# A change to a kernel

A Trainium2 kernel in Tile for eight cores. Each change is traced through the code before it is run; then its result is given, and at the end why.

## The inputs

From the reference program:

~~~python
D_MODEL = 1024
BATCH = 1
SEQ = 256
DEPTH = 2
GRID_W = 64
CTX_LEN = 256
HEAD_DIM = 64
ATT_Q_HEADS = 8
ATT_KV_HEADS = 2
ATT_WINDOW = 128
ATT_BLOCK = 128
RET_HEADS = 4
RET_CHUNK = 128
RET_K_SCALE = HEAD_DIM ** -0.5
CONV_CH = 256
CONV_WIDTH = 31
ROPE_BASE = 10000.0
ROPE_FREQS = HEAD_DIM // 4
D_ATT = ATT_Q_HEADS * HEAD_DIM
D_RET = RET_HEADS * HEAD_DIM
D_MIX = D_ATT + D_RET + CONV_CH
ATT_KV_W = ATT_KV_HEADS * HEAD_DIM
C_ATT_K = 0
C_ATT_V = C_ATT_K + ATT_KV_W
C_RET_K = C_ATT_V + ATT_KV_W
C_RET_V = C_RET_K + D_RET
KV_COLS = C_RET_V + D_RET
C_ATT_Q = KV_COLS
C_RET_Q = C_ATT_Q + D_ATT
C_RET_G = C_RET_Q + D_RET
C_CONV = C_RET_G + D_RET
IN_COLS = C_CONV + 2 * CONV_CH
D_FF = 2816
N_EXPERTS = 8
TOP_K = 2
D_FF_EXPERT = 3584
N_DENSE = (DEPTH + 1) // 2
N_MOE = DEPTH // 2
EPS = 1e-6
NEG_INF = -1e30
kernel_name = 'hybrid_parallel_heads_dit_block'
~~~

The reference program's inputs, by name, type and shape, before any split over the cores:

~~~text
x: bfloat16 [1, 256, 1024]
c: bfloat16 [1, 1024]
ctx: bfloat16 [1, 256, 1024]
c_ctx: bfloat16 [1024]
ada_w: bfloat16 [2, 1024, 6144]
ada_b: bfloat16 [2, 6144]
norm1_w: bfloat16 [2, 1024]
norm2_w: bfloat16 [2, 1024]
w_in: bfloat16 [2, 1024, 2304]
w_out: bfloat16 [2, 1024, 1024]
q_norm_w: bfloat16 [2, 64]
k_norm_w: bfloat16 [2, 64]
attn_sink: bfloat16 [2, 8]
ret_decay_f: bfloat16 [2, 4]
ret_decay_b: bfloat16 [2, 4]
ret_gn_w: bfloat16 [2, 256]
conv_w: bfloat16 [2, 31, 256]
conv_b: bfloat16 [2, 256]
conv_ln_w: bfloat16 [2, 256]
conv_ln_b: bfloat16 [2, 256]
ffn_w_gate: bfloat16 [1, 1024, 2816]
ffn_w_up: bfloat16 [1, 1024, 2816]
ffn_w_down: bfloat16 [1, 2816, 1024]
router_w: bfloat16 [1, 1024, 8]
moe_w_gate: bfloat16 [1, 8, 1024, 3584]
moe_w_up: bfloat16 [1, 8, 1024, 3584]
moe_w_down: bfloat16 [1, 8, 3584, 1024]
~~~

## The kernel

This version passes the check below. Parts that the changes do not touch are left out, as marked.

~~~python
import math
import numpy as np
import ml_dtypes
import concourse.bass as bass
import concourse.tile as tile
from concourse import mybir
F32, F16, BF, I32, U32 = mybir.dt.float32, mybir.dt.float16, mybir.dt.bfloat16, mybir.dt.int32, mybir.dt.uint32
ALU = mybir.AluOpType
ACT = mybir.ActivationFunctionType
AX = mybir.AxisListType
R8 = ("core_a", "core_b", "hbm")
GROUP = [list(range(8))]
# ... lines 13 to 68 left out
def kernel(tc, ins, outs):
# ... lines 70 to 89 left out
    def load(out, in_, after=None):
# ... lines 91 to 109 left out
        inflight.append((r.ins.name, cost))
# ... lines 111 to 122 left out
    with ExitStack() as stk:
# ... lines 124 to 128 left out
        mp = mid.enter_context(tc.sbuf_pool(name="mp", bufs=1))
# ... lines 130 to 150 left out
        dec = cp.tile([128, 6], BF, name="dec")
# ... lines 152 to 167 left out
        g.dma_start(dec[:, 0:2], ins["ret_decay_f"][:, 0:1].rearrange("l a -> a l").to_broadcast([128, 2]))
        g.dma_start(dec[:, 2:4], ins["ret_decay_b"][:, 0:1].rearrange("l a -> a l").to_broadcast([128, 2]))
        g.dma_start(dec[:, 4:6], ins["attn_sink"][:, 0:1].rearrange("l a -> a l").to_broadcast([128, 2]))
# ... lines 171 to 183 left out
        def load_w(l, lo=0, hi=9, after=None):
# ... lines 185 to 191 left out
            for i_, (dst, src, n) in list(enumerate(segs))[lo:hi]:
                load(w[:, :, dst:dst + n],
                     ins["w_in"][l, :, bass.ds(src, n)].rearrange("(k p) c -> p k c", p=128),
                     after=sent[0] if (l, i_) == (0, 0) else after if i_ == lo else None)
            W[l] = w
        sent = []
# ... lines 198 to 214 left out
        LND = math.log(0.125 / 16.0)
        lnd = cp.tile([128, 1], F32, name="lnd")
        v.memset(lnd[:], LND)
# ... lines 218 to 240 left out
        v.tensor_scalar(cs[:], cs[:], 1.0, None, ALU.add)
# ... lines 242 to 246 left out
        def sums(st):
            junk = mp.tile([128, 1024], BF, tag="B2b", name="junk")
            junk2 = mp.tile([128, 1024], BF, tag="B2c", name="junk2")
# ... lines 250 to 260 left out
        def ada_send(ps, nt, name):
            snd = cp.tile([128, nt * 2], F32, name=f"{name}s")
            sent.append(v.tensor_copy(snd[:], ps[:, 0:2 * nt]))
# ... lines 264 to 282 left out
        for l in range(2):
            for nm, r0 in (("conv_ln_w", 16), ("conv_ln_b", 20)):
                small.append((vecs2[r0 + 2 * l:r0 + 2 * l + 2, :].rearrange("t (r p) -> t r p", p=16),
# ... lines 286 to 296 left out
        Wo = [None, None]
        def load_wo(l, tag, after=None):
            w = wtile([128, 8, 1024], BF, tag, f"Wo{l}")
            j = 0
            for lo, nt in ((768, 2), (0, 4), (512, 2)):
                view = ins["w_out"][l, lo:lo + 128 * nt, :].rearrange("(r t p) c -> t r p c", t=nt, p=16)
                for t in range(nt):
                    load(w[:, j, :], view[t], after=after if j == 1 else None)
                    j += 1
            Wo[l] = w
        load_wo(0, "g3")
        wf = wtile([128, 8 * 704 + 3 * 1024], BF, "g4", "wf")
        wfg = wf[:, 0:5632].rearrange("p (k c) -> p k c", k=8)
        wfd = wf[:, 5632:8704].rearrange("p (k c) -> p k c", k=3)
        pieces(wfg[:, :, 0:352], ins["ffn_w_gate"][0, :, :].rearrange("(k p) c -> p k c", p=128), 4)
        pieces(wfg[:, :, 352:704], ins["ffn_w_up"][0, :, :].rearrange("(k p) c -> p k c", p=128), 4)
        pieces(wfd[:, 0:2, :], ins["ffn_w_down"][0, 0:256, :].rearrange("(k p) c -> p k c", p=128), 2)
        load(wfd[0:96, 2, :], ins["ffn_w_down"][0, 256:352, :])
        load_w(1)
        def modscale(vt, wcol, sc, name):
            m = cp.tile([128, 8, 2], F32, name=name)
            v.scalar_tensor_tensor(m[:], sc, 1.0, vt[:, wcol:wcol + 8].unsqueeze(2).to_broadcast([128, 8, 2]),
                                   ALU.add, ALU.mult)
            return m
        sA1 = [None, None]
        sB1 = [None, None]
        cw4 = cp.tile([62, 128], BF, name="cw4")
        v.tensor_copy(cw4[:].rearrange("p (q c) -> p q c", q=4), cw[:].unsqueeze(1).to_broadcast([62, 4, 32]))
        bcw = bank(BF)
        pe.transpose(bcw[:, 0:62], cw4[:], identb[0:62, 0:62])
        cwT = cp.tile([128, 62], F32, name="cwT")
        v.tensor_copy(cwT[:], bcw[:, 0:62])
        dgs = [None, None]
        def make_diag(l, lo, hi, eng=None, after=None):
            if dgs[l] is None:
                dgs[l] = mp.tile([128, 31, 128], F16, tag="diag", name=f"dg{l}")
            for k in range(lo, hi):
                r = (eng or v).tensor_scalar(dgs[l][:, k, :], identh, cwT[:, l * 31 + k:l * 31 + k + 1], None, ALU.mult)
                if after is not None:
                    tc.add_manual_dep(r.ins, after.ins.name,
                                      mybir.DependencyInfo(mybir.DependencyClass.Sync, mybir.DependencyReason.DATA),
                                      reason="leave the queue to the exchanges")
        hTd = [xp.tile([128, 4, 8, 32], F16, tag=f"hT{q}", name="hTd") for q in range(2)]
        hTa = [xp.tile([128, 4, 8, 32], F16, tag=f"N{q}", name="hTa") for q in range(2)]
        rs = [cp.tile([128, 2], F32, name=f"rs{q}") for q in range(2)]
        dgr = [mp.tile([128, 2, 128], F16, name=f"dgr{q}") for q in range(2)]
        def scales(st):
            rstd(rs[st][:], ss[st][:], 1.0 / 1024, ss[st][:])
            for hf in range(2):
                v.tensor_scalar(dgr[st][:, hf, :], identh, rs[st][:, hf:hf + 1], None, ALU.mult)
        def turn(st):
            for kk in (0, 2, 1, 3):
                b_ = bank()
                pst[st][kk] = b_
                for ki in range(2):
                    for hf in range(2):
                        pe.matmul(b_[:, ki * 256 + hf * 128:ki * 256 + hf * 128 + 128],
                                  xall[st][:, hf, (2 * kk + ki) * 128:(2 * kk + ki + 1) * 128],
                                  dgr[st][:, hf, :], start=True, stop=True)
        def modulate(st, ks=(0, 4, 1, 5, 2, 6, 3, 7)):
            for k in ks:
                src = pst[st][k // 2][:, (k % 2) * 256:(k % 2) * 256 + 256].rearrange("p (r t) -> p r t", t=32)
                if k < 4:
                    v.tensor_scalar(hTd[st][:, k], src, sA1[0][:, k, st:st + 1], sB1[0][:, k, st:st + 1],
                                    ALU.mult, ALU.add)
                else:
                    s.activation(hTa[st][:, k - 4], src, ACT.Identity, bias=sB1[0][:, k, st:st + 1],
                                 scale=sA1[0][:, k, st:st + 1])
        def h0(st, k):
            return (hTd[st][:, k] if k < 4 else hTa[st][:, k - 4]).rearrange("p r t -> p (r t)")
        lg = cp.tile([128, 4], F32, name="lg")
        lt = cp.tile([128, 4], F32, name="lt")
        decf = cp.tile([128, 6], F32, name="decf")
        nsk = cp.tile([128, 2], F32, name="nsk")
# ... lines 371 to 388 stand in the diff
        def decay_ends(l):
            decay_tile(l)
            return [decay_end(l, 0), decay_end(l, 1)]
        def decay_end(l, q):
            e = mp.tile([128, 512], F32, tag=f"P{q}", name="de")
            s.activation(e[:], diff, ACT.Exp, bias=b256[:, 2 * q + l:2 * q + l + 1], scale=(lg, nlb)[q][:, l:l + 1])
            return e
        def decay_sum(l, e):
            v.tensor_tensor(D[l][:, 2:4, :].rearrange("p a i -> p (a i)"), e[0][:], e[1][:], ALU.add)
        def decay_own(l):
            t1 = mp.tile([128, 512], F32, tag="B2b", name="dt1")
            v.tensor_scalar(t1[:], diff, nlb[:, l:l + 1], None, ALU.mult)
            v.scalar_tensor_tensor(t1[:], diff, lg[:, l:l + 1], t1[:], ALU.mult, ALU.min)
            return t1
        def decay_exp(l, t1):
            s.activation(D[l][:, 0:2, :].rearrange("p a i -> p (a i)"), t1[:], ACT.Exp, bias=lnd[:])
        TA = cp.tile([128, 2, 2, 2, 64], F16, name="TA")
        TB = cp.tile([128, 2, 2, 2, 64], F16, name="TB")
        def rope_tables(l):
            w_ = qkw[:, l, :, :]
            for hf in range(2):
                v.tensor_tensor(TA[:, l, hf], w_, ropec[:, hf:hf + 1, :].to_broadcast([128, 2, 64]), ALU.mult)
                wsw = w_.rearrange("p q (a h f) -> p q a h f", a=2, h=2)
                so = TB[:, l, hf].rearrange("p q (a h f) -> p q a h f", a=2, h=2)
                sn = ropes[:, hf:hf + 1, :].to_broadcast([128, 2, 64]).rearrange("p q (a h f) -> p q a h f", a=2, h=2)
                for hh in range(2):
                    v.tensor_tensor(so[:, :, :, hh, :], wsw[:, :, :, 1 - hh, :], sn[:, :, :, hh, :], ALU.mult)
        vT2 = cp.tile([128, 28], F32, name="vT2")
        def late_vectors():
            bv2 = bank(BF)
            pe.transpose(bv2[:, 0:28], vecs2[:], identb[0:28, 0:28])
            v.tensor_copy(vT2[:], bv2[:, 0:28])
        xres = cp.tile([128, 2, 8, 32], F32, name="xres0")
        def own_tokens():
            pso = bank(BF)
            for k in range(8):
                pe.transpose(pso[:, k * 64:k * 64 + 64], xown[:, k * 128:k * 128 + 128], identb[0:64, 0:64])
# ... lines 426 to 444 stand in the diff
        modulate(1)
        mixed = []
        def mixer(l, hk, hooks):
            w = W[l]
            last = l == 1
            ns = 1 if last else 2
            N = ns * 256
            T = ns * 32
            sts = (1, 0) if not last else (0,)
            pB, pT, pA = bank(), [bank(), bank()], bank()
            def hook(name):
                if name in hooks:
                    hooks[name]()
            def proj_b(st):
                for k in range(8):
                    pe.matmul(pB[:, st * 256:st * 256 + 256], w[:, k, 384:512], hk(st, k), start=k == 0, stop=k == 7)
            def proj_t(st):
                lo = 64 if last and st else 0
                for hf in range(2):
                    for k in range(8):
                        pe.matmul(pT[st][:, hf * 256 + lo:hf * 256 + 256], hk(st, k)[:, hf * 128:hf * 128 + 128],
                                  w[:, k, lo:256], start=k == 0, stop=k == 7)
            pA2 = bank() if last else pA
            def proj_a(st):
                o = pA2[:, 0:256] if last and st else pA[:, st * 256:st * 256 + 256]
                for k in range(8):
                    pe.matmul(o, w[:, k, 256:384], hk(st, k), start=k == 0, stop=k == 7)
            eg = mp.tile([128, 512], F32, tag="eg", name="eg")
            gs = slice(64, 128)
            pad = pads[l]
            qk = mp.tile([128, 2, 2, 128], F16, tag="qk", name="qk")
            V = mp.tile([128, 2, 2, 128], F16, tag="V", name="V")
            s2 = mp.tile([128, 8], F32, tag="s2", name="s2")
            r2 = mp.tile([128, 8], F32, tag="r2", name="r2")
            pv = [pT[st][:].rearrange("p (h c) -> p h c", h=2) for st in range(2)]
            n_ = [mp.tile([128, 2, 128], F16, tag=f"n{st}", name="n_") for st in range(2)]
            t1 = mp.tile([128, 2, 128], F16, tag="rt1", name="rt1")
            t2 = mp.tile([128, 2, 128], F16, tag="rt2", name="rt2")
            qT = mp.tile([64, 512], F16, tag="qT", name="qT")
            kT = mp.tile([64, 512], F16, tag="kT", name="kT")
            rk = mp.tile([64, 512], F16, tag="rk", name="rk")
            rq = mp.tile([64, 512], F16, tag="rq", name="rq")
            SD = [mp.tile([128, 4, 256], F16, tag="SD", name="SD"), mp.tile([128, 2, 256], F16, tag="SDc", name="SDc")]
            sg = mp.tile([128, 512], F16, tag="sg", name="sg")
            def gate(steps=False):
                def run():
                    s.activation(eg[gs, 0:N], pB[gs, 0:N], ACT.Exp, scale=-1.0)
                    yield
                    s.activation(eg[gs, 0:N], eg[gs, 0:N], ACT.Ln, bias=1.0)
                    yield
                    s.activation(eg[gs, 0:N], eg[gs, 0:N], ACT.Exp, scale=-1.0)
                if steps:
                    return run()
                list(run())
            def conv_in():
                for q in range(2 * ns):
                    st, hf = q // 2, q % 2
                    lo, hi = hf * 128 - 15, hf * 128 + 143
                    a, b = max(lo, 0), min(hi, 256)
                    v.tensor_tensor(pad[q * 32:q * 32 + 32, a - lo:b - lo], pB[0:32, st * 256 + a:st * 256 + b],
                                    eg[96:128, st * 256 + a:st * 256 + b], ALU.mult)
            def gated():
                v.tensor_tensor(sg[64:96, 0:N], eg[64:96, 0:N], pB[64:96, 0:N], ALU.mult)
            def squares(st):
                sq = mp.tile([128, 2, 128], F16, tag=f"sq{st}", name="sq")
                s.activation(sq[:], pv[st][:, :, 0:128], ACT.Square, scale=0.0625)
                v.reduce_sum(s2[:, 4 * st:4 * st + 4], sq[:].rearrange("p h (q d) -> p (h q) d", q=2), axis=AX.X)
            def rms(lo, hi):
                rstd(r2[:, lo:hi], s2[:, lo:hi], 4.0, s2[:, lo:hi])
            def normed(st):
                rb = r2[:, 4 * st:4 * st + 4].rearrange("p (h q) -> p h q", h=2).unsqueeze(3).to_broadcast([128, 2, 2, 64])
                v.tensor_tensor(n_[st][:].rearrange("p h (q d) -> p h q d", q=2),
                                pv[st][:, :, 0:128].rearrange("p h (q d) -> p h q d", q=2), rb, ALU.mult)
            def turned(st):
                if st == 1:
                    v.tensor_tensor(qk[:, 1], n_[1][:], qkw[:, l].rearrange("p q d -> p (q d)").unsqueeze(1).to_broadcast([128, 2, 128]), ALU.mult)
                else:
# ... lines 522 to 527 left out
                    v.tensor_tensor(qk[:, 0], t1[:], t2[:], ALU.add)
# ... lines 529 to 546 left out
            def context_turn():
# ... lines 548 to 551 left out
                v.tensor_scalar(nm[:, 0:2], mx[:, 0:2], -0.125, nsk[:, l:l + 1], ALU.mult, ALU.min)
                warm(2)
            own = []
            def own_scores():
                for hf in range(2):
                    b_ = bank()
                    own.append(b_)
                    off = 128 if hf == 0 else 0
                    pe.matmul(b_[:, 0:256], qT[:, hf * 128:hf * 128 + 128], kT[:, 0:256], start=True, stop=False)
                    pe.matmul(b_[:, off:off + 128], identb, mask0 if hf == 0 else mask1, start=False, stop=True)
            def own_max(hf):
                v.reduce_max(mx[:, hf:hf + 1], own[hf][:, 0:256], axis=AX.X)
            mx = mp.tile([128, 4], F32, tag="mx", name="mx")
            nm = mp.tile([128, 4], F32, tag="nm", name="nm")
            rjobs = {1: [(1, 0), (1, 1)], 0: [(0, 0), (0, 1), (1, 0), (1, 1)]}
            rbank = {}
            def ret_scores(st, pi):
                b_ = bank()
                rbank[(st, pi)] = b_
                for jj in range(2):
                    ks, kh = rjobs[st][pi + jj]
                    pe.matmul(b_[:, jj * 256:jj * 256 + 256], rk[:, ks * 256 + kh * 128:ks * 256 + kh * 128 + 128],
                              rq[:, st * 256:st * 256 + 256], start=True, stop=True)
            def decayed(st, pi):
                v.tensor_tensor(SD[st][:, pi:pi + 2, :], rbank[(st, pi)][:].rearrange("p (a i) -> p a i", a=2),
                                D[l][:, pi:pi + 2, :], ALU.mult)
            def conv():
                pcv = bank()
                np_ = 64 * ns
                for k in range(31):
                    pe.matmul(pcv[0:np_, 0:128], dgs[l][0:np_, k, 0:np_], pad[0:np_, k:k + 128], start=k == 0, stop=k == 30)
                return pcv
            def conv_out(pcv):
                mixc = mp.tile([32, 8, ns, 32], F16, tag="mixc", name="mixc")
                for q in range(2 * ns):
                    st, hf = q // 2, q % 2
                    s.activation(mixc[:, hf * 4:hf * 4 + 4, st, :],
                                 pcv[q * 32:q * 32 + 32, 0:128].rearrange("p (d t) -> p d t", t=32),
                                 ACT.Identity, bias=vT2[q * 32:q * 32 + 32, 26 + l:27 + l])
                mrc = mp.tile([128, 2, T], F16, tag="mrc", name="mrc")
                xchg(mrc[:], mrc[:], mixc[:].rearrange("p d s t -> p d (s t)"), rearrange="R (t p) S f -> S (R p) t f", sizes={"t": 2})
                return mrc
            if last:
                proj_t(0)
                squares(0)
                hook("context_a")
                proj_b(0)
                gate_steps = gate(True)
                next(gate_steps)
                hooks["context_b"](gate_steps)
                proj_a(0)
                warm(5)
                next(gate_steps, None)
                conv_in()
                s.copy(rk[:, 0:256], pA[0:64, 0:256])
                v.tensor_copy(rq[:, 0:256], pA[64:128, 0:256])
                rms(0, 4)
                normed(0)
                turned(0)
                s.copy(V[:, 0], pv[0][:, :, 128:256])
                ret_scores(0, 0)
                pcv = conv()
                decayed(0, 0)
                gated()
                transposed(0)
                mrc = conv_out(pcv)
                proj_t(1)
                own_scores()
                context_keys()
                s.copy(rk[:, 256:512], pA2[0:64, 0:256])
                context_turn()
                ret_scores(0, 2)
                s.copy(V[:, 1], pv[1][:, :, 128:256])
            else:
# ... lines 626 to 661 stand in the diff
            es = mp.tile([128, 4], F32, tag="es", name="es")
            for st in sts:
                nk = 512 if st == 0 else 256
                sb = []
                for hf in range(2) if last else ():
                    b_ = own[hf]
                    pe.matmul(b_[:, 256:512], qT[:, hf * 128:hf * 128 + 128], kT[:, 256:512], start=True, stop=True)
                    v.reduce_max(mx[:, 2 + hf:3 + hf], b_[:, 256:512], axis=AX.X)
                    v.scalar_tensor_tensor(nm[:, hf:hf + 1], mx[:, 2 + hf:3 + hf], -0.125, nm[:, hf:hf + 1], ALU.mult, ALU.min)
                    s.activation(P[st][:, hf, 0:nk], b_[:, 0:nk], ACT.Exp, bias=nm[:, hf:hf + 1], scale=0.125,
                                 accum_out=sm[:, hf:hf + 1])
                for hf in range(2) if not last else ():
                    b_ = bank()
                    sb.append(b_)
                    lhs = qT[:, st * 256 + hf * 128:st * 256 + hf * 128 + 128]
                    if st == 0:
                        pe.matmul(b_[:, 0:512], lhs, kT[:, 0:512], start=True, stop=False)
                        off = 128 if hf == 0 else 0
                        pe.matmul(b_[:, off:off + 128], identb, mask0 if hf == 0 else mask1, start=False, stop=True)
                    else:
                        pe.matmul(b_[:, 0:256], lhs, kT[:, 256:512], start=True, stop=True)
                    c_ = 2 * st + hf
                    v.reduce_max(mx[:, c_:c_ + 1], b_[:, 0:nk], axis=AX.X)
                    v.tensor_scalar(nm[:, c_:c_ + 1], mx[:, c_:c_ + 1], -0.125, nsk[:, l:l + 1], ALU.mult, ALU.min)
                    s.activation(P[st][:, hf, 0:nk], b_[:, 0:nk], ACT.Exp, bias=nm[:, c_:c_ + 1], scale=0.125,
# ... lines 687 to 692 stand in the diff
            pr = bank()
            decayed(0, 2)
            for st in sts:
                for n2, (ks, kh) in enumerate(rjobs[st]):
                    pe.matmul(pr[0:64, st * 256:st * 256 + 256], V[:, ks, kh, 64:128],
                              SD[st][:, n2, :], start=n2 == 0, stop=n2 == len(rjobs[st]) - 1)
            oT = mp.tile([64, 512], F16, tag="oT", name="oT")
            c0 = 0
            c1 = 2 * ns
            s.activation(es[:, c0:c1], nm[:, c0:c1], ACT.Exp, bias=decf[:, 4 + l:5 + l])
            s.copy(oT[:, 0:N], pr[0:64, 0:N])
            v.tensor_tensor(sm[:, c0:c1], sm[:, c0:c1], es[:, c0:c1], ALU.add)
            v.reciprocal(sm[:, c0:c1], sm[:, c0:c1])
            pcn = bank()
            pe.matmul(pcn[:, 0:N], pc[:], oT[:, 0:N], start=True, stop=True)
            rsq = mp.tile([64, 512], BF, tag="rsq", name="rsq")
            s.activation(rsq[:, 0:N], pcn[0:64, 0:N], ACT.Square)
            PT = [mp.tile([128, 4, 256], F16, tag="PT", name="PT"), mp.tile([128, 2, 256], F16, tag="PTc", name="PTc")]
            dr = {}
            for st in sts:
                for hf in range(2):
                    c_ = 2 * st + hf
                    dr[c_] = mp.tile([128, 128], F16, tag=f"dr{c_}", name="dr")
                    v.tensor_scalar(dr[c_][:], identh, sm[:, c_:c_ + 1], None, ALU.mult)
            pm = bank()
            for t in range(2):
                pe.matmul(pm[:, 0:T], onech, mrc[:, t, :], start=t == 0, stop=t == 1)
            cen = mp.tile([128, 2, T], F32, tag="cen", name="cen")
            v.tensor_tensor(cen[:], mrc[:], pm[:, 0:T].unsqueeze(1).to_broadcast([128, 2, T]), ALU.subtract)
            msq = mp.tile([128, 2, T], BF, tag="msq", name="msq")
            s.activation(msq[:], cen[:], ACT.Square)
            pvr = bank()
            first = True
            rr = mp.tile([128, 512], F32, tag="B2b", name="rr")
            for st in sts:
                nk = 512 if st == 0 else 256
                for hf in range(2):
                    bt = bank()
                    for kt in range(nk // 128):
                        pe.matmul(bt[:, kt * 128:kt * 128 + 128], P[st][:, hf, kt * 128:kt * 128 + 128],
                                  dr[2 * st + hf][:], start=True, stop=True)
                    dst = PT[st][:, :, hf * 128:hf * 128 + 128]
                    src = bt[:, 0:nk].rearrange("p (k q) -> p k q", q=128)
                    if hf == 0:
                        s.copy(dst, src)
                    else:
                        v.tensor_copy(dst, src)
                    if first and hf == 0:
                        pe.matmul(pvr[:, 0:N], ones64[0:64, :], rsq[:, 0:N], start=True, stop=True)
                        if not last:
                            first = False
                            rstd(rr[64:96, 0:N], pvr[64:96, 0:N], 1.0, rr[64:96, 0:N], eps=1)
                if last:
                    rstd(rr[64:96, 0:N], pvr[64:96, 0:N], 1.0, rr[64:96, 0:N], eps=1)
            pv2 = bank()
            for t in range(2):
                pe.matmul(pv2[:, 0:T], onec, msq[:, t, :], start=t == 0, stop=t == 1)
            cr = mp.tile([128, T], F32, tag="cr", name="cr")
            rstd(cr[:], pv2[:, 0:T], 1.0, cr[:])
            po = bank()
            mixa = mp.tile([64, 8, ns, 32], F16, tag="mixa", name="mixa")
            for st in sts:
                nt = 4 if st == 0 else 2
                for kt in range(nt):
                    ks, kh = (kt // 2, kt % 2) if st == 0 else (1, kt)
                    pe.matmul(po[0:64, st * 256:st * 256 + 256], V[:, ks, kh, 0:64], PT[st][:, kt, :],
                              start=kt == 0, stop=kt == nt - 1)
            for st in sts:
                lm = s.copy(mixa[:, :, st, :], po[0:64, st * 256:st * 256 + 256].rearrange("p (d t) -> p d t", t=32))
            ry = mp.tile([128, 512], F32, tag="B2c", name="ry")
            v.tensor_tensor(ry[64:96, 0:N], pcn[64:96, 0:N], rr[64:96, 0:N], ALU.mult)
            mixr = mp.tile([128, 8, ns, 32], F16, tag="mixr", name="mixr")
            for st in range(ns):
                v.scalar_tensor_tensor(mixr[64:96, :, st, :],
# ... lines 767 to 771 left out
            for t in range(2):
                v.tensor_scalar(cen[:, t, :], cen[:, t, :], vT2[:, 16 + 2 * l + t:17 + 2 * l + t],
                                vT2[:, 20 + 2 * l + t:21 + 2 * l + t], ALU.mult, ALU.add)
# ... lines 775 to 786 left out
            hook("sent")
            warm(3 if last else 5)
            mixed.append(lm)
            return [mcn[:, 0, :], mcn[:, 1, :]] + [mra[:, t, :] for t in range(4)] + [mrr[:, 0, :], mrr[:, 1, :]]
        def post_mix(l, kt, xres, h2dt, fill=()):
            ns = 1 if l == 1 else 2
            T = ns * 32
            po = bank()
            pe.matmul(po[:, 0:8 * T], identb, zer[:, 0:8 * T], start=True, stop=False)
            for j in range(8):
                for m in range(8):
                    pe.matmul(po[:, m * T:m * T + T], Wo[l][:, j, m * 128:m * 128 + 128], kt[j],
                              start=False, stop=j == 7 and m == 7)
            x1 = mp.tile([128, ns, 8, 32], F32, tag=f"x1{l}", name="x1")
            sq = mp.tile([128, ns, 8, 32], BF, tag="xsq", name="xsq")
            xs = mp.tile([128, ns, 8, 32], h2dt if h2dt == F32 else F16, tag="xs", name="xs")
            h2 = mp.tile([128, ns, 8, 32], h2dt, tag=f"h2{l}", name="h2")
            pov = po[:, 0:8 * T].rearrange("p (m s t) -> p s m t", m=8, s=ns)
            r1 = mp.tile([128, ns, 32], F32, tag="r1", name="r1")
            def first(st):
                v.tensor_tensor(x1[:, st], pov[:, st], G1[l][:, :, st:st + 1].to_broadcast([128, 8, 32]), ALU.mult)
                v.tensor_tensor(x1[:, st], x1[:, st], xres[:, st], ALU.add)
                s.activation(sq[:, st], x1[:, st], ACT.Square)
                v.tensor_tensor(xs[:, st], x1[:, st], sA2[l][:, :, st:st + 1].to_broadcast([128, 8, 32]), ALU.mult)
                pq = bank()
                fill[st]()
                for k in range(8):
                    pe.matmul(pq[:, 0:32], onesd, sq[:, st, k, :], start=k == 0, stop=k == 7)
                rstd(r1[:, st], pq[:, 0:32], 1.0, r1[:, st])
            def by_token():
                v.tensor_tensor(x1[:, 0], pov[:, 0], G1[l][:, :, 0:1].to_broadcast([128, 8, 32]), ALU.mult)
                v.tensor_tensor(x1[:, 0], x1[:, 0], xres[:, 0], ALU.add)
                def even_odd(ap):
                    return ap.rearrange("q k (p t) -> q k t p", t=2)
                def plain(ap):
                    return ap.rearrange("q k (t p) -> q k t p", t=2)
                s.activation(plain(sq[:, 0]), even_odd(x1[:, 0]), ACT.Square)
                v.tensor_tensor(plain(xs[:, 0]), even_odd(x1[:, 0]),
                                sA2[l][:, :, 0:1].unsqueeze(3).to_broadcast([128, 8, 2, 16]), ALU.mult)
                xsb = mp.tile([128, 8, 32], BF, tag="h3b", name="xsb")
                v.tensor_tensor(plain(xsb[:]), even_odd(x1[:, 0]),
                                sA2[l][:, :, 0:1].unsqueeze(3).to_broadcast([128, 8, 2, 16]), ALU.mult)
                x3h = mp.tile([128, 8, 32], F16, tag="x3h", name="x3h")
                s.copy(plain(x3h[:]), even_odd(x1[:, 0]))
                pqt, pl = bank(), bank()
                for k in range(8):
                    pe.matmul(pqt[0:32, 0:1], sq[:, 0, k, :], onesd[:, 0:1], start=k == 0, stop=k == 7)
                for k in range(8):
                    pe.matmul(pl[0:32, 0:8], xs[:, 0, k, :], rtf[:, k, :], start=k == 0, stop=k == 7)
                rt = cp.tile([32, 2], F32, name="rt")
                rstd(rt[:, 1:2], pqt[0:32, 0:1], 1.0, rt[:, 0:1])
                lgt = cp.tile([32, 8], F32, name="lgt")
                mx8 = cp.tile([32, 8], F32, name="mx8")
                ix8 = cp.tile([32, 8], U32, name="ix8")
                v.scalar_tensor_tensor(lgt[:], pl[0:32, 0:8], rt[:, 1:2], rbias[:], ALU.mult, ALU.add)
                v.max(mx8[:], lgt[:])
                v.max_index(ix8[:], mx8[:], lgt[:])
                return x3h, xsb, mx8, ix8, rt
            def second(st):
                v.tensor_tensor(xs[:, st], xs[:, st], r1[:, st].unsqueeze(1).to_broadcast([128, 8, 32]), ALU.mult)
                sb_ = sB2[l][:, :, st:st + 1].to_broadcast([128, 8, 32])
                last_h2.append(v.tensor_tensor(h2[:, st], xs[:, st], sb_, ALU.add))
                xchg(h2T[st][:], h2T[st][:], h2[:, st], repeat="R p k t -> S p R k t")
            if l == 1:
                warm(3)
                return by_token()
            for st in range(ns):
                first(st)
            for st in range(ns):
                second(st)
            return x1, h2
        G1, sB2, sA2, G2 = [None] * 2, [None] * 2, [None] * 2, [None] * 2
        ads = {}
        def start0():
            tokf = cp.tile([128, 2], F32, name="tokf")
            v.tensor_copy(tokf[:], tokid_h)
# ... lines 863 to 876 stand in the diff
            own_tokens()
            ad = ads[0]
# ... lines 879 to 885 stand in the diff
        last_h2 = []
        x1, h2 = post_mix(0, kt0, xres, BF, [lambda: ada_mm(psa, A1, 768, range(3)), lambda: ada_mm(psa, A1, 768, range(3, 6))])
        load_wo(1, "g5", last_h2[0])
        load(rtr[:], ins["router_w"][0, :, :].rearrange("(k p) e -> p k e", p=128))
        load(pg[:], pgd[bass.ds(pid, 1), :, :].rearrange("a p c -> p (a c)"))
        ads[1] = ada_send(psa, 6, "ad1")
        warm(7)
        rope_tables(1)
        decay_sum(1, decay_ends(1))
        decay_exp(1, decay_own(1))
        def vectors1():
            ad = ads[1]
            G1[1], sB2[1], G2[1] = ad[:, 16:24, :], ad[:, 24:32, :], ad[:, 40:48, :]
            sA2[1] = modscale(vT2, 8, ad[:, 32:40, :], "sA21")
            sA1[1] = modscale(vT, 24, ad[:, 8:16, :], "sA11")
            sB1[1] = ad[:, 0:8, :]
        x2 = cp.tile([128, 2, 8, 32], F32, name="x2")
        gus, sgts = {}, {}
        def up_mm(st, j):
            M = 128 if j < 2 else 96
            pgu = gus[(st, j)] = bank()
            for u in range(2):
                for k in range(8):
                    pe.matmul(pgu[0:M, u * 256:u * 256 + 256], wfg[:, k, u * 352 + j * 128:u * 352 + j * 128 + M],
                              h2T[st][:, :, k, :].rearrange("p r t -> p r t"), start=k == 0, stop=k == 7)
        def up_exp(st, j):
            M = 128 if j < 2 else 96
            sgt = sgts[(st, j)] = mp.tile([128, 256], F32, tag=("PTc", "SDc")[(3 * st + j) % 2], name="fs")
            s.activation(sgt[0:M, :], gus[(st, j)][0:M, 0:256], ACT.Exp, scale=-1.0)
            s.activation(sgt[0:M, :], sgt[0:M, :], ACT.Ln, bias=1.0)
            s.activation(sgt[0:M, :], sgt[0:M, :], ACT.Exp, scale=-1.0)
        def up_mul(st, j):
            if st not in facts:
                facts[st] = mp.tile([128, 3, 256], BF, tag=f"P{st}", name="fa")
            act, pgu, sgt = facts[st], gus[(st, j)], sgts[(st, j)]
            M = 128 if j < 2 else 96
            v.tensor_tensor(sgt[0:M, :], pgu[0:M, 0:256], sgt[0:M, :], ALU.mult)
            last_act[0] = v.tensor_tensor(act[0:M, j, :], pgu[0:M, 256:512], sgt[0:M, :], ALU.mult)
        def ffn_up(st, j):
            up_mm(st, j)
            up_exp(st, j)
            up_mul(st, j)
        facts = {}
        last_act = [None]
        def later_diag(lo, hi):
            make_diag(1, lo, hi, g, last_act[0])
        def ffn_down(st, act, ahead=None):
            ys = xp.tile([128, 8, 8, 32], BF, tag=f"X{st}", name="ys")
            pys = [bank() for _ in range(4)] if ahead else None
            def mm(py, m, js):
                for j in js:
                    M = 128 if j < 2 else 96
                    pe.matmul(py[:, (m % 2) * 256:(m % 2) * 256 + 256], wfd[0:M, j, m * 128:m * 128 + 128], act[0:M, j, :],
                              start=j == 0, stop=j == 2)
            if ahead:
                for b in range(4):
                    mm(pys[b], 2 * b, (0, 1))
                ahead()
            for mm_ in range(4):
                py = pys[mm_] if ahead else bank()
                mm(py, 2 * mm_, (2,) if ahead else range(3))
                mm(py, 2 * mm_ + 1, range(3))
                dst = ys[:, :, 2 * mm_:2 * mm_ + 2, :].rearrange("p d m t -> p m d t")
                src = py[:].rearrange("p (m d t) -> p m d t", m=2, t=32)
                if mm_ % 2 == 0:
                    v.tensor_copy(dst, src)
                else:
                    last_act[0] = s.copy(dst, src)
            yr = xp.tile([128, 8, 256], BF, tag=f"N{st}", name="yr")
            xchg(yr[:], yr[:], ys[:].rearrange("p d m t -> p d (m t)"), rearrange="R p S f -> S p R f")
            return yr
        carry = {}
        last_h1 = [None]
# ... lines 959 to 963 left out
        def residual_sum(st, pz):
            zv = pz[:, 0:256].rearrange("p (k t) -> p k t", k=8)
            v.tensor_tensor(x2[:, st], zv, G2[0][:, :, st:st + 1].to_broadcast([128, 8, 32]), ALU.mult)
            v.tensor_tensor(x2[:, st], x2[:, st], x1[:, st], ALU.add)
# ... lines 968 to 976 left out
        def next_norm(st, steps=None):
# ... lines 978 to 988 left out
            last_h1[0] = v.tensor_tensor(h1[:].rearrange("p t k -> p k t"), xs[:], sB1[1][:, :, st:st + 1].to_broadcast([128, 8, 32]), ALU.add)
# ... lines 990 to 992 left out
        make_diag(1, 27, 31)
# ... lines 994 to 1014 left out
        def load_wd(c, pairs, pool, tag, after=None):
# ... lines 1016 to 1020 left out
        def load_pair(c, p_, after=None):
# ... lines 1022 to 1027 left out
        def load_gu(e, hold=None):
            def held(i_):
                return (hold or {}).get(i_)
            if e != 6:
                w_ = wtile([128, 9 if e == 3 else 8, 896], BF, ("g1", "g2", "g3", "g4", "g0", "g5", "", "g1")[e], f"wgu{e}")
                wgu.append(w_)
# ... lines 1034 to 1065 left out
        kt1 = mixer(1, h1f, dict(bias=router_bias, context_a=lambda: residual(1, yr1), context_b=lambda steps: (next_norm(1, steps), later_loads())))
# ... lines 1067 to 1085 left out
        v.tensor_tensor(dm[:, 0:1], mx8[:, 1:2], mx8[:, 0:1], ALU.subtract)
# ... lines 1087 to 1107 left out
        wgu.append(ep.tile([128, 7, 896], BF, name="wgu6"))
# ... lines 1109 to 1118 left out
        v.tensor_tensor(Mb[:], og[:, :, 0], og[:, :, 1], ALU.add)
        v.tensor_scalar(dm[:, 0:1], dm[:, 1:2], 1.0, None, ALU.add)
# ... lines 1121 to 1144 left out
        for t in range(2):
            v.tensor_scalar(Sg[0][t][:], iota_h, dst[:, t, 0:1], None, ALU.is_equal)
            v.scalar_tensor_tensor(Sel[:, t], iota_h, dst[:, t, 1:2], Sg[0][t][:], ALU.is_equal, ALU.add)
# ... lines 1148 to 1166 left out
        for ei, (en, et) in enumerate(zip(eng3, (ET.PE, ET.Activation, ET.DVE))):
# ... lines 1168 to 1176 left out
            if ei == 0:
                for k in range(8):
                    shift_ = sB2[1][:, k, 0:1]
                    if k % 2 == 0:
                        v.tensor_scalar(hsall[:, k * 512:k * 512 + 512], B[k][:], shift_, None, ALU.add)
# ... lines 1182 to 1199 left out
        def gate_up(e):
# ... lines 1201 to 1205 left out
            acts.append(a_)
# ... lines 1207 to 1240 left out
        def combine(i_, c, n):
# ... lines 1242 to 1251 left out
            v.tensor_tensor(ofs[:], pf[:, m0 * 32:(m0 + nm) * 32].rearrange("p (t c) -> p t c", t=2),
                            xres[:, :, m0 * 16:(m0 + nm) * 16], ALU.add)
# ... lines 1254 to 1351 left out
~~~

## The check

Each version is built for the chip and then run in the instruction-level simulator with its race detector on. The run must end, and the outputs must be finite and agree with the reference within bounds. A version can fail by a data race, a semaphore race, a deadlock, NaN or inf, wrong values, a read of memory that it has not written, or a refusal by the build. The simulator fills memory that was never written with NaN and refuses most reads of bytes that still belong to an earlier tile. Tile gives a tile its slot at its first write; tiles of one tag take their slots in the order in which the code first writes them, while other ready work may be reordered; a deadlock over slots is found when the kernel is built.

## Change 1, to the kernel above

~~~diff
--- before.py
+++ after.py
@@ -371,18 +371,18 @@
         nlb = cp.tile([128, 2], F32, name="nlb")
         b256 = cp.tile([128, 4], F32, name="b256")
         def decay_params():
-            v.tensor_copy(decf[:], dec[:])
-            v.tensor_scalar(nsk[:], decf[:, 4:6], -1.0, None, ALU.mult)
-            v.tensor_scalar(lt[:], decf[:, 0:4], -1.0, None, ALU.mult)
-            v.tensor_tensor(lt[:], lt[:], decf[:, 0:4], ALU.max)
-            v.tensor_scalar(lg[:], decf[:, 0:4], 0.0, None, ALU.min)
+            g.tensor_copy(decf[:], dec[:])
+            g.tensor_scalar(nsk[:], decf[:, 4:6], -1.0, None, ALU.mult)
+            g.tensor_scalar(lt[:], decf[:, 0:4], 0.0, 2.0, ALU.max, ALU.mult)
+            g.tensor_tensor(lt[:], lt[:], decf[:, 0:4], ALU.subtract)
+            g.tensor_scalar(lg[:], decf[:, 0:4], 0.0, None, ALU.min)
         def decay_logs():
             s.activation(lt[:], lt[:], ACT.Exp, scale=-1.0)
             s.activation(lt[:], lt[:], ACT.Ln, bias=1.0)
         def decay_lines():
-            v.tensor_tensor(lg[:], lg[:], lt[:], ALU.subtract)
-            v.tensor_scalar(nlb[:], lg[:, 2:4], -1.0, None, ALU.mult)
-            v.tensor_scalar(b256[:], lg[:], 256.0, LND, ALU.mult, ALU.add)
+            g.tensor_tensor(lg[:], lg[:], lt[:], ALU.subtract)
+            g.tensor_scalar(nlb[:], lg[:, 2:4], -1.0, None, ALU.mult)
+            g.tensor_scalar(b256[:], lg[:], 256.0, LND, ALU.mult, ALU.add)
         D = [None, None]
         def decay_tile(l):
             D[l] = mp.tile([128, 4, 256], F16, tag="D", name=f"D{l}")
@@ -426,19 +426,21 @@
             v.tensor_copy(xres[:].rearrange("p s k t -> p k s t"),
                           pso[:, 0:512].rearrange("p (k s t) -> p k s t", k=8, s=2))
         pst = [[None] * 4, [None] * 4]
-        make_diag(0, 8, 31, g)
+        decay_params()
+        make_diag(0, 8, 12, g)
         warm(2)
         scales(0)
-        decay_params()
-        decay_logs()
         turn(0)
         warm(2)
         sums(1)
-        decay_lines()
         sA1[0] = modscale(vT, 16, ad0a[:, 8:16, :], "sA10")
         sB1[0] = ad0a[:, 0:8, :]
         modulate(0, (0,))
         scales(1)
+        decay_logs()
+        make_diag(0, 12, 16, g)
+        decay_lines()
+        make_diag(0, 16, 31, g)
         modulate(0, (4, 1, 5, 2, 6, 3, 7))
         turn(1)
         warm(2)
@@ -626,36 +628,34 @@
                 hook("tables")
                 proj_t(0)
                 squares(0)
-                hook("start")
                 rms(0, 4)
                 normed(0)
-                hook("end0")
                 turned(0)
                 proj_t(1)
                 squares(1)
                 rms(4, 8)
-                hook("end1")
                 normed(1)
                 turned(1)
                 proj_b(0), proj_b(1)
+                gate()
+                hook("diag")
                 transposed(0)
-                hook("diag")
-                gate()
                 proj_a(0)
+                conv_in()
                 transposed(1)
                 proj_a(1)
-                conv_in()
+                hook("start")
                 s.copy(rk[:], pA[0:64, :])
                 s.copy(rq[:, 0:N], pA[64:128, 0:N])
                 hook("exps")
                 pcv = conv()
+                late_vectors()
                 ret_scores(1, 0)
                 ret_scores(0, 0)
+                decayed(1, 0)
+                mrc = conv_out(pcv)
                 for st in range(2):
                     s.copy(V[:, st], pv[st][:, :, 128:256])
-                late_vectors()
-                decayed(1, 0)
-                mrc = conv_out(pcv)
                 gated()
             P = [mp.tile([128, 2, 512], F16, tag=f"P{st}", name="P") for st in range(ns)]
             sm = mp.tile([128, 4], F32, tag="sm", name="sm")
@@ -687,6 +687,7 @@
                                  accum_out=sm[:, c_:c_ + 1])
                 if st == 1:
                     ret_scores(0, 2)
+                    hook("ends")
                     decayed(0, 0)
                     hook("squared")
             hook("bias")
@@ -863,14 +864,11 @@
             for q in range(2):
                 v.tensor_scalar(df[:, q * 256:q * 256 + 256], iota_h[:, 0:256], tokf[:, q:q + 1], None, ALU.subtract)
             ads["t1"] = decay_own(0)
-        def end0():
+        def exps0():
             decay_tile(0)
-            ads["e"] = [decay_end(0, 0)]
-        def end1():
-            ads["e"].append(decay_end(0, 1))
-        def exps0():
             decay_exp(0, ads["t1"])
-            decay_sum(0, ads["e"])
+        def ends0():
+            decay_sum(0, [decay_end(0, 0), decay_end(0, 1)])
         def squared0():
             ads[0] = ada(A0b, 256, 4, "ad0b")
         def sent0():
@@ -879,7 +877,7 @@
             G1[0], sB2[0] = ad[:, 0:8, :], ad[:, 8:16, :]
             sA2[0] = modscale(vT2, 0, ad[:, 16:24, :], "sA20")
             G2[0] = ad[:, 24:32, :]
-        kt0 = mixer(0, h0, dict(tables=lambda: rope_tables(0), start=start0, end0=end0, end1=end1, diag=lambda: make_diag(0, 0, 8), exps=exps0, squared=squared0, sent=sent0))
+        kt0 = mixer(0, h0, dict(tables=lambda: rope_tables(0), start=start0, diag=lambda: make_diag(0, 0, 8), exps=exps0, ends=ends0, squared=squared0, sent=sent0))
         h2T = [xp.tile([128, 8, 8, 32], BF, tag=f"hT{q}", name="h2T") for q in range(2)]
         hT1 = [xp.tile([128, 8, 32, 8], F16, tag=f"hT{q}", name="hT1") for q in range(2)]
         psa = bank()
~~~

### Trace

1. Hunks in order.
   - Hunk 1: `decay_params` and `decay_lines` move from `v` to `g`. `lt` becomes 2·max(x,0) − x. Buffers: `dec`, `decf`, `nsk`, `lt`, `lg`, `nlb`, `b256`.
   - Hunk 2: `decay_params`, `decay_logs`, `decay_lines` and the pieces of `make_diag(0, ...)` are reordered. The pieces are 8–12, 12–16 and 16–31, tag `diag`.
   - Hunk 3: inside `mixer`, the hooks `end0`/`end1` go. `start`, `gate`, `conv_in`, `late_vectors`, `decayed(1, 0)`, `conv_out` and the `V` copies move. PSUM banks and tag `B2b` are touched.
   - Hunk 4: `hook("ends")` is added in the score loop after stream 1.
   - Hunk 5: `end0`/`end1` are replaced by `ends0`, which writes tags `P0` and `P1`. `decay_tile(0)` moves into `exps0`, tag `D`.
   - Hunk 6: the hook dictionary is renamed to match.

2. Hunk 1, legality and arithmetic. All operands (`dec` bf16, the rest F32) come from `cp` or are immediates, and `cp` tiles such as `lnd` are written by `v.memset` and used as SBUF biases. The Trainium skill bars GpSimd from PSUM, and no operand here is a `bank()`. For x = 3, lt = 6 − 3 = 3; for x = −3, lt = 0 + 3 = 3. That is |x|, as before with max(−x, x). Values hold.

3. Hunk 2, order. `decay_params()` writes `lt` and `lg`; `decay_logs()` updates `lt` on scalar; `decay_lines()` then reads `lt`. These follow each other in the traced code, so semaphores are generated from reads and writes. `nsk` is first read in the mixer's `nm` line, much later. The pieces 8–12, 12–16, 16–31 plus the hook's 0–8 cover 0–31 exactly, with all 31 columns of `dg0` written before `conv()`.

4. Hunk 3, first reads. `gate()` writes `eg[64:128]` from `pB` after both `proj_b` calls; `conv_in` follows it and reads `eg[96:128]`. `late_vectors()` comes before `conv_out`, which reads `vT2` as bias. `hook("start")` defines `ads["t1"]` through `decay_own(0)` before `hook("exps")` reads it. `exps0` calls `decay_tile(0)` before `decay_exp`, and `decayed(1, 0)` reads `D[0][:, 0:2]` afterwards. No name is missing.

5. Hunk 3, banks. Would the moved `late_vectors` bank wait on something that waits on it? If eight banks rotate, a recycled `pB` needs `gated()`, which reads only `eg` and `pB`; a recycled `pT[st]` needs the `V` copy, which reads only `pT[st]`. Neither reads `bv2`, `pcv` or a score bank. The definition of `bank()` and the body of `transposed` are left out, so the exact rotation stays uncounted; the printed dependencies contain no loop here.

6. Hunks 4 and 5, the tags. `mp` is opened with `bufs=1`. `decay_end` takes `mp.tile([128, 512], F32, tag=f"P{q}", name="de")`. The mixer takes `P = [mp.tile([128, 2, 512], F16, tag=f"P{st}", name="P") for st in range(ns)]`. So `de` for q = 0 shares one slot with `P[0]`, and `de` for q = 1 shares one slot with `P[1]`. Before the change both `de` tiles were written and summed by `exps0` ahead of any write to `P`. Now the position is inside `for st in sts`, with sts = (1, 0) in layer 0.

7. Trip 1, st = 1. For hf = 0 and 1, `s.activation(P[st][:, hf, 0:nk], ...)` writes `P[1]`: slot `P1` goes to `P[1]`. The trip then reaches `if st == 1:`, and `hook("ends")` runs `decay_sum(0, [decay_end(0, 0), decay_end(0, 1)])`. `decay_end(0, 0)` writes `de` in slot `P0`, which is free of `P[0]` since st = 0 has not been reached. `decay_end(0, 1)` needs slot `P1`, which `P[1]` holds. Trip 2, st = 0, writes `P[0]` and needs slot `P0`, which `de0` holds. First-write order is therefore P1: `P[1]`, `de1`; P0: `de0`, `P[0]`.

8. When is `P[1]` released? Its readers are `pe.matmul(bt[:, kt * 128:...], P[st][:, hf, ...], dr[2 * st + hf][:], ...)` with st = 1, so they need `dr[2]` and `dr[3]`. Those come from `sm[:, c_:c_ + 1]` after `v.reciprocal(sm[:, c0:c1], sm[:, c0:c1])`. With ns = 2, c0 = 0 and c1 = 4, so the reciprocal covers all four columns.

9. Could the reciprocal avoid stream 0? Columns 0 and 1 of `sm` are written by stream 0's exponentials through `accum_out=sm[:, c_:c_ + 1]`, the same instructions that write `P[0]`. The single reciprocal reads those columns, so it must follow the writes to `P[0]`, however finely dependencies are tracked.

10. When does `P[0]` get its slot? When `de0` is released, after its only reader `v.tensor_tensor(D[l][:, 2:4, :]..., e[0][:], e[1][:], ALU.add)`. That add also reads `e[1]`, which is `de1`. The cycle is: `de1` waits for the release of `P[1]`; that waits for the st = 1 transposing matmuls; those wait for `dr[2]`, the reciprocal, `sm[:, 0:2]` and the write of `P[0]`; that waits for the release of `de0`; that waits for `decay_sum`; that waits for `de1`.

11. Can reordering break it? Moving other ready work does not help, since tiles of one tag are first written in code order and every edge is a slot or data dependency. Writing `de1` ahead of `P[1]` would invert tag `P1`. More buffers would, but `bufs=1` is printed. Layer 1 calls `decay_sum(1, decay_ends(1))` outside the loop, after the layer 0 `P` tiles are read, and is not affected.

12. Remaining place: `t1` in `B2b` now lives from `start` to `exps`, and the next printed user of the tag, `rr`, is written after `decay_exp` has read it. No second loop.

13. Weighing. The slot cycle over `P0` and `P1` is met on every schedule and is found while slots are allotted at build time, before any value is computed. Bank rotation is the only unprinted doubt, and it does not affect this cycle. The forecast is a deadlock over slots.

Verdict before the run: it deadlocks (chance of passing: 3 in 100).

### Result

The version deadlocked.

~~~text
concourse.bass_interp.DeadlockException: Deadlock detected!
Tile de_649 (needed by I-650, InstActivation from kernel.py::81) is waiting for a slot of tag 'P1' of pool 'mp' (bufs=1); all of that tag's slots are held by P_631.
If the tiles on a line above must be live at the same time, raise bufs= for their tag or give some of them another tag.
Core 0, ins I-651, InstTensorTensor from kernel.py::81 deadlocked waiting for instruction I-650, InstActivation from kernel.py::81 to complete in instruction I-651
Core 0, ins I-652, InstTensorTensor from kernel.py::81 deadlocked waiting for instruction I-651, InstTensorTensor from kernel.py::81 to start in instruction I-652
Core 0, ins I-696, InstRemoteDMABroadcastHostgenTriggerAnt from kernel.py::121 deadlocked waiting for instruction I-691, InstTensorCopy from kernel.py::81 to complete in instruction I-696
Core 0, ins I-697, InstRemoteWaitInc from kernel.py::122 deadlocked waiting for instruction I-696, InstRemoteDMABroadcastHostgenTriggerAnt from kernel.py::121 to complete in instruction I-697
Core 0, ins I-703, InstActivation from concourse/kerne
~~~

## Trying a fix

Steps 6 to 10 found it: `P_631` is `P[1]`, `de_649` the second `de`, I-650 its Exp and I-651 the add in `decay_sum`. Both `de` tiles must leave tags `P0` and `P1`; `B2b` and `B2c` have no printed live tile there. The message is cut after `concourse/kerne`.

~~~diff
--- before.py
+++ after.py
@@ -391,5 +391,5 @@
             return [decay_end(l, 0), decay_end(l, 1)]
         def decay_end(l, q):
-            e = mp.tile([128, 512], F32, tag=f"P{q}", name="de")
+            e = mp.tile([128, 512], F32, tag=("B2b", "B2c")[q], name="de")
             s.activation(e[:], diff, ACT.Exp, bias=b256[:, 2 * q + l:2 * q + l + 1], scale=(lg, nlb)[q][:, l:l + 1])
             return e
~~~

`t1` has its last read in `exps0`, before `ends`; `rr` and `ry` are first written after `decay_sum`. In layer 1 the sum precedes `decay_own`, so both slots are released in order. Each `de` takes 2048 bytes per partition, as `junk`, `junk2`, `rr` and `ry` do, so no slot grows. What remains is a left-out user of either tag, or a bank or exchange fault hidden behind the deadlock; passing is likely. Chance of passing: 84 in 100.

The patched version passed the check.

The run confirms that the patch cures the deadlock and that no left-out use of `B2b` or `B2c` blocks the build; the patched version was not run on a chip. "Both `de` tiles must leave" is too strong: with the q = 1 tile alone moved, `decay_sum` could run and free `P0`. In layer 1, for instance, `dt1` now waits in `B2b` for `decay_sum(1, ...)`. The change stays whole.

## Why change 1 failed

The deciding rule is that one slot is handed on in code order of first writes, and that a deadlock over slots is found at build time; both come from the stated check. Before the change, `end0` and `end1` wrote the `de` tiles and `exps0` summed them ahead of the score loop. In both `P` tags the `de` tile therefore came first and was released without needing any `P` tile.

On a chip. The build stops while the instructions are being ordered, so no program exists and nothing reaches a chip.

The trace in hindsight. The forecast was right, and steps 6 to 10 decided it. Step 5 leaves the bank rotation open because `bank()` is left out; the patched version keeps that order of banks and passes, so the doubt closes.

To carry over. When the first write of a tile is moved, compare its tag with the tags written between the old place and the new one. For each tile that takes a slot over from an earlier tile, check that no reader of the earlier tile depends on the new tile. With bufs=1 the earlier tile is always the one written just before it in that tag.
